# Output-projection tail of the mixer rewritten as a timed event list: new placement of the mixed operands, weight sums accumulated by DMA, DVE and ScalarE order fixed by hand

A Trainium2 kernel in Tile, reviewed for correctness before it was run.

## The reference

~~~python
import math
import jax, jax.numpy as jnp
from jax import lax
import numpy as np
D_MODEL = 1024
BATCH = 1
SEQ = 512
DEPTH = 1
HEAD_DIM = 64
N_DIFF_HEADS = (D_MODEL // 2) // (2 * HEAD_DIM)
N_DIL_HEADS = (D_MODEL // 2) // HEAD_DIM
DIFF_WIDTH = N_DIFF_HEADS * 2 * HEAD_DIM
DIL_WIDTH = N_DIL_HEADS * HEAD_DIM
MIX_WIDTH = DIFF_WIDTH + DIL_WIDTH
D_FF = 256 * ((8 * D_MODEL // 3 + 255) // 256)
DILATED_CONFIGS = ((128, 1), (512, 4), (2048, 16))
NUM_BUCKETS = 32
MAX_DISTANCE = 2048
N_BIAS_COLS = 2 * N_DIFF_HEADS + N_DIL_HEADS
Q_BLOCK = 128
EPS = 1e-6
kernel_name = 'hybrid_diffattn_dilated_macaron'
def rmsnorm(x, g):
    x32 = x.astype(jnp.float32)
    y = x32 * lax.rsqrt(jnp.mean(x32 * x32, axis=-1, keepdims=True) + EPS)
    return (y * g.astype(jnp.float32)).astype(x.dtype)
def swiglu(x, w_gate, w_up, w_down):
    return (jax.nn.silu(x @ w_gate) * (x @ w_up)) @ w_down
def t5_bucket(dist):
    n = jnp.maximum(dist, 0)
    max_exact = NUM_BUCKETS // 2
    nf = jnp.maximum(n, 1).astype(jnp.float32)
    large = max_exact + (jnp.log(nf / max_exact) / math.log(MAX_DISTANCE / max_exact)
                         * (NUM_BUCKETS - max_exact)).astype(jnp.int32)
    large = jnp.minimum(large, NUM_BUCKETS - 1)
    return jnp.where(n < max_exact, n, large)
def lambda_init(layer):
    return 0.8 - 0.6 * math.exp(-0.3 * layer)
def diff_attention(q, k, v, lam, bias_table):
    B, H, _, S, Dh = q.shape
    nb = S // Q_BLOCK
    scale = Dh ** -0.5
    k_pos = jnp.arange(S)
    q_blocks = q.reshape(B, H, 2, nb, Q_BLOCK, Dh).transpose(3, 0, 1, 2, 4, 5)
    v32 = v.astype(jnp.float32)
    table = bias_table.astype(jnp.float32)
    def one_block(args):
        q_blk, start = args
        s = jnp.einsum('bhmqd,bhmkd->bhmqk', q_blk, k).astype(jnp.float32) * scale
        dist = (start + jnp.arange(Q_BLOCK))[:, None] - k_pos[None, :]
        bias = table[t5_bucket(dist)].transpose(2, 0, 1).reshape(H, 2, Q_BLOCK, S)
        s = jnp.where(dist >= 0, s + bias, -jnp.inf)
        p = jax.nn.softmax(s, axis=-1)
        a = p[:, :, 0] - lam * p[:, :, 1]
        return jnp.einsum('bhqk,bhkd->bhqd', a, v32)
    out = lax.map(one_block, (q_blocks, jnp.arange(nb) * Q_BLOCK))
    return out.transpose(1, 2, 0, 3, 4).reshape(B, H, S, 2 * Dh)
def dilated_branch(q, k, v, window, dil, bias_table):
    B, H, S, Dh = q.shape
    W = window // dil
    Ld = S // dil
    nb = -(-Ld // W)
    Lp = nb * W
    scale = Dh ** -0.5
    def regroup(t):
        t = t.reshape(B, H, Ld, dil, Dh).transpose(0, 1, 3, 2, 4)
        t = jnp.pad(t, ((0, 0), (0, 0), (0, 0), (0, Lp - Ld), (0, 0)))
        return t.reshape(B, H, dil, nb, W, Dh)
    def with_prev(t):
        prev = jnp.pad(t, ((0, 0), (0, 0), (0, 0), (1, 0), (0, 0), (0, 0)))[:, :, :, :nb]
        return jnp.concatenate([prev, t], axis=4)
    qg = regroup(q)
    kw = with_prev(regroup(k))
    vw = with_prev(regroup(v))
    s = jnp.einsum('bhrnqd,bhrnkd->bhrnqk', qg, kw).astype(jnp.float32) * scale
    a_idx = jnp.arange(W)[:, None]
    c_idx = jnp.arange(2 * W)[None, :]
    dist = a_idx + W - c_idx
    key_idx = jnp.arange(nb)[:, None, None] * W - W + c_idx[None]
    valid = ((dist >= 0) & (dist <= W))[None] & (key_idx >= 0)
    bias = bias_table.astype(jnp.float32)[t5_bucket(dist * dil)].transpose(2, 0, 1)
    s = jnp.where(valid, s + bias[None, :, None, None], -jnp.inf)
    m = jnp.max(s, axis=-1)
    e = jnp.exp(s - m[..., None])
    l = jnp.sum(e, axis=-1)
    o = jnp.einsum('bhrnqk,bhrnkd->bhrnqd', e, vw.astype(jnp.float32)) / l[..., None]
    def restore(t):
        tail = t.shape[5:]
        t = t.reshape((B, H, dil, Lp) + tail)[:, :, :, :Ld]
        t = jnp.moveaxis(t, 2, 3)
        return t.reshape((B, H, S) + tail)
    return restore(o), restore(m), restore(l)
def dilated_attention(q, k, v, bias_table):
    outs = [dilated_branch(q, k, v, w, d, bias_table) for (w, d) in DILATED_CONFIGS]
    m_all = jnp.stack([br[1] for br in outs])
    l_all = jnp.stack([br[2] for br in outs])
    o_all = jnp.stack([br[0] for br in outs])
    wts = l_all * jnp.exp(m_all - jnp.max(m_all, axis=0, keepdims=True))
    wts = wts / jnp.sum(wts, axis=0, keepdims=True)
    return jnp.sum(wts[..., None] * o_all, axis=0)
def token_mixer(h, w_in, w_out, lq1, lk1, lq2, lk2, subln_gain, rel_bias, layer):
    B, S, _ = h.shape
    proj = h @ w_in
    qa, ka, va, qb, kb, vb = jnp.split(
        proj, [DIFF_WIDTH, 2 * DIFF_WIDTH, 3 * DIFF_WIDTH,
               3 * DIFF_WIDTH + DIL_WIDTH, 3 * DIFF_WIDTH + 2 * DIL_WIDTH], axis=-1)
    qa = qa.reshape(B, S, N_DIFF_HEADS, 2, HEAD_DIM).transpose(0, 2, 3, 1, 4)
    ka = ka.reshape(B, S, N_DIFF_HEADS, 2, HEAD_DIM).transpose(0, 2, 3, 1, 4)
    va = va.reshape(B, S, N_DIFF_HEADS, 2 * HEAD_DIM).transpose(0, 2, 1, 3)
    lam0 = lambda_init(layer)
    f32 = jnp.float32
    lam = (jnp.exp(jnp.sum(lq1.astype(f32) * lk1.astype(f32)))
           - jnp.exp(jnp.sum(lq2.astype(f32) * lk2.astype(f32))) + lam0)
    oa = diff_attention(qa, ka, va, lam, rel_bias[:, :2 * N_DIFF_HEADS])
    oa = rmsnorm(oa, subln_gain) * (1.0 - lam0)
    oa = oa.transpose(0, 2, 1, 3).reshape(B, S, DIFF_WIDTH)
    qb = qb.reshape(B, S, N_DIL_HEADS, HEAD_DIM).transpose(0, 2, 1, 3)
    kb = kb.reshape(B, S, N_DIL_HEADS, HEAD_DIM).transpose(0, 2, 1, 3)
    vb = vb.reshape(B, S, N_DIL_HEADS, HEAD_DIM).transpose(0, 2, 1, 3)
    ob = dilated_attention(qb, kb, vb, rel_bias[:, 2 * N_DIFF_HEADS:])
    ob = ob.transpose(0, 2, 1, 3).reshape(B, S, DIL_WIDTH)
    mixed = jnp.concatenate([oa, ob], axis=-1).astype(h.dtype)
    return mixed @ w_out
def setup_inputs(seed: int = 0) -> dict:
    key = jax.random.key(seed)
    ks = jax.random.split(key, 20)
    f32 = jnp.float32
    nrm = lambda k, shape, scale: jax.random.normal(k, shape, f32) * scale
    gain = lambda k, shape: 1.0 + 0.05 * jax.random.normal(k, shape, f32)
    return {
        'x': jax.random.normal(ks[0], (BATCH, SEQ, D_MODEL), f32),
        'ffn1_norm': gain(ks[1], (DEPTH, D_MODEL)),
        'ffn1_w_gate': nrm(ks[2], (DEPTH, D_MODEL, D_FF), D_MODEL ** -0.5),
        'ffn1_w_up': nrm(ks[3], (DEPTH, D_MODEL, D_FF), D_MODEL ** -0.5),
        'ffn1_w_down': nrm(ks[4], (DEPTH, D_FF, D_MODEL), D_FF ** -0.5),
        'mix_norm': gain(ks[5], (DEPTH, D_MODEL)),
        'w_in': nrm(ks[6], (DEPTH, D_MODEL, 3 * MIX_WIDTH), D_MODEL ** -0.5),
        'lambda_q1': nrm(ks[7], (DEPTH, HEAD_DIM), 0.1),
        'lambda_k1': nrm(ks[8], (DEPTH, HEAD_DIM), 0.1),
        'lambda_q2': nrm(ks[9], (DEPTH, HEAD_DIM), 0.1),
        'lambda_k2': nrm(ks[10], (DEPTH, HEAD_DIM), 0.1),
        'subln_gain': gain(ks[11], (DEPTH, 2 * HEAD_DIM)),
        'w_out': nrm(ks[12], (DEPTH, MIX_WIDTH, D_MODEL), MIX_WIDTH ** -0.5),
        'ffn2_norm': gain(ks[13], (DEPTH, D_MODEL)),
        'ffn2_w_gate': nrm(ks[14], (DEPTH, D_MODEL, D_FF), D_MODEL ** -0.5),
        'ffn2_w_up': nrm(ks[15], (DEPTH, D_MODEL, D_FF), D_MODEL ** -0.5),
        'ffn2_w_down': nrm(ks[16], (DEPTH, D_FF, D_MODEL), D_FF ** -0.5),
        'rel_bias': nrm(ks[17], (NUM_BUCKETS, N_BIAS_COLS), 0.3),
        'final_norm': gain(ks[18], (D_MODEL,)),
    }
def reference(x, ffn1_norm, ffn1_w_gate, ffn1_w_up, ffn1_w_down, mix_norm, w_in,
              lambda_q1, lambda_k1, lambda_q2, lambda_k2, subln_gain, w_out,
              ffn2_norm, ffn2_w_gate, ffn2_w_up, ffn2_w_down, rel_bias, final_norm):
    for layer in range(DEPTH):
        x = x + 0.5 * swiglu(rmsnorm(x, ffn1_norm[layer]),
                             ffn1_w_gate[layer], ffn1_w_up[layer], ffn1_w_down[layer])
        x = x + token_mixer(rmsnorm(x, mix_norm[layer]), w_in[layer], w_out[layer],
                            lambda_q1[layer], lambda_k1[layer], lambda_q2[layer], lambda_k2[layer],
                            subln_gain[layer], rel_bias, layer)
        x = x + 0.5 * swiglu(rmsnorm(x, ffn2_norm[layer]),
                             ffn2_w_gate[layer], ffn2_w_up[layer], ffn2_w_down[layer])
    return rmsnorm(x, final_norm)
_drawn_inputs = setup_inputs
def setup_inputs(seed=0):
    import zlib
    import numpy as np
    out = dict(_drawn_inputs(seed))
    spreads = {}
    factors = {'lambda_k1': 25.056,
     'lambda_q2': 27.944,
     'lambda_k2': 42.028,
     'ffn2_norm': 3.125,
     'lambda_q1': 8.0,
     'mix_norm': 3.91}
    for name, (base, spread) in spreads.items():
        noise = np.random.default_rng([zlib.crc32(name.encode()), seed]).standard_normal(out[name].shape)
        drawn = base * np.exp(spread * noise) if base else spread * noise
        out[name] = __import__('jax').numpy.asarray(drawn.astype(out[name].dtype))
    for name, factor in factors.items():
        out[name] = (out[name] * factor).astype(out[name].dtype)
    return out
~~~

## The kernel before

This version passed the check below.

Parts that the change does not touch are left out, as marked.

~~~python
import heapq
import math
from contextlib import ExitStack
import numpy as np
import concourse.bacc as _bacc
import concourse.bass as bass
import concourse.tile as _tile
from concourse import mybir
from concourse._compat import with_exitstack
from concourse.bass_utils import run_bass_kernel_spmd as _run
from concourse.masks import make_identity
F32 = mybir.dt.float32
F32R = mybir.dt.float32r
I32 = mybir.dt.int32
AF = mybir.ActivationFunctionType
ALU = mybir.AluOpType
AX = mybir.AxisListType
P = 128
S = 512
D = 1024
FF = 2816
KD = D // P
JF = FF // P
HD = 64
NQ = S // P
EPS = 1e-6
LAM0 = 0.8 - 0.6 * math.exp(-0.3 * 0)
NB = 32
MAXD = 2048
RL = 640
BIG = 1.0e30
LAM_MAX = 1.0e30
WARM = 7
DIRECT = (0, 7)
EARLY = (5, 3)
PAIRED = (6, 4)
PLAIN = 6
SEVEN = (("a11", "w", "b11"), ("s3", "z", "t3"), ("s2", "x", "t2"), ("a12", "w", "b21"),
         ("s1", "y", "t1"), ("a22", "x", "t4"), ("s4", "y", "b22"))
LAST_SEVEN = SEVEN[:4] + (SEVEN[5], SEVEN[4], SEVEN[6])
PAIR_SLOTS = ((6, 7, 16, 17, 18, 19, 20), (28, 29, 30, 31, 32, 33, 21),
              (34, 35, 36, 37, 38, 39, 40), (41, 42, 12, 13, 43, 14, 15))
GROUP_SUMS = (((8, 9), (10, 11), (8, 9), (10, 11)), ((8, 9), (10, 11), (0, 1), (2, 3)))
STEP, PLAIN_STEP = 1410, 4080
HS = S // 2
ODD, WIDE = 13, 51
PLACE = 1024 + 64
F32_MAX = 3.4028234e38
PSUM = bass.MemoryType.PSUM
DRAM = bass.MemoryType.DRAM
OFF = [0, 128, 384, 768]
@with_exitstack
def tile_macaron(ctx: ExitStack, tc, xs, xT, wf, wgu1, wst1, wd1, wdg1, wqk, wv, wo, wgu2, wst2, wd2,
                 wdg2, lams, relb, onehot, addc, out):
    nc = tc.nc
    V, A, G, T = nc.vector, nc.scalar, nc.gpsimd, nc.tensor
    ctx.enter_context(tc.manual_schedule(engines={mybir.EngineType.PE}))
    cp = ctx.enter_context(tc.tile_pool(name="cp", bufs=1))
    sl = ctx.enter_context(tc.tile_pool(name="sl", bufs=1))
    tp = ctx.enter_context(tc.tile_pool(name="tp", bufs=2))
    wp = ctx.enter_context(tc.tile_pool(name="wp", bufs=3))
    sp = ctx.enter_context(tc.tile_pool(name="sp", bufs=4))
    pp = ctx.enter_context(tc.tile_pool(name="pp", bufs=4, space=PSUM))
    dp = ctx.enter_context(tc.tile_pool(name="dp", bufs=1, space=DRAM))
    def slot(i, nm, dt=F32):
        return sl.tile([P, S], dt, tag=f"slot{i}", name=nm)
    def mm_bank(nm):
        return pp.tile([P, S], F32, tag="mm", name=nm, bufs=4)
    cp.tile([P, 96], F32, tag="pad", name="pad")
    xh = [cp.tile([P, S], F32R, tag=f"xh{k}", name=f"xh{k}") for k in range(KD)]
    xl = [cp.tile([P, S], F32R, tag=f"xl{k}", name=f"xl{k}") for k in range(KD)]
    sq = cp.tile([P, S], F32, tag="sq", name="sq")
    ones_m = cp.tile([P, P], F32, tag="ones", name="ones_m")
    ident = cp.tile([P, P], F32, tag="ident", name="ident")
    x = [None] + [cp.tile([P, S], F32, tag=f"x{k}", name=f"x{k}")[:] for k in range(1, KD)]
    x0 = sp.tile([P, S + 4 * KD + 1], F32, tag="x0", name="x0", bufs=1)
    sm = x0[:, S:]
    x[0] = x0[:, :S]
    w_all = wp.tile([P, 6 * PLACE], F32R, tag="w", name="w", bufs=1)
# ... lines 80 to 84 left out
    def load_w(src, nm, n=1024, shift=0):
        raw = wp.tile([P, 1024], F32, tag="raw", name=f"raw_{nm}")
# ... lines 87 to 95 left out
    def mm3(po, wh, wl, mh, ml, first, last, on=False):
        T.matmul(po, wh, mh, start=first, stop=False, skip_group_check=on)
        T.matmul(po, wh, ml, start=False, stop=False, skip_group_check=on)
        T.matmul(po, wl, mh, start=False, stop=last, skip_group_check=on)
    def gain(norm, k):
        return sm[:, norm * KD + k:norm * KD + k + 1]
    def split_x(k, norm, h, l, both=False):
        g = gain(norm, k)
        if both:
# ... lines 105 to 112 left out
    def square_x(k):
        if k == 0:
            A.activation(sq[:], x[k], AF.Square)
        else:
            t = tp.tile([P, S], F32, tag="ob", name=f"sqt{k}")
            A.activation(t[:], x[k], AF.Square)
            G.tensor_tensor(sq[:], sq[:], t[:], op=ALU.add)
    def rsqrt_steps(v, n, nm):
        yi = sp.tile([P, n], I32, tag=f"yi{n}", name=f"yi_{nm}", bufs=2)
        t = sp.tile([P, n], F32, tag=f"yt{n}", name=f"yt_{nm}", bufs=2)
# ... lines 123 to 136 left out
    def rstd(nm, res):
        def means():
            ps = pp.tile([P, S], F32, tag="s", name=f"st_{nm}", bufs=2)
# ... lines 140 to 142 left out
            v = sp.tile([P, NQ], F32, tag="nv", name=f"nv_{nm}", bufs=1)
            V.tensor_scalar_add(v[:], ps[:, :NQ], EPS)
            y = rsqrt_small(v[:], NQ, nm)
            col = res["col"] = sp.tile([P, NQ], F32, tag="rcol", name=f"rcol_{nm}", bufs=1)
            V.tensor_copy(col[:], y)
            dg = res["dg"] = tp.tile([P, S], F32, tag="ptb", name=f"dg_{nm}")
            for i in range(NQ):
                V.tensor_scalar_mul(dg[:, i * P:(i + 1) * P], ident[:], col[:, i:i + 1])
        def spread():
            pb = pp.tile([P, S], F32, tag="s", name=f"bc_{nm}", bufs=2)
            T.matmul(pb[:], ones_m[:], res["dg"][:], start=True, stop=True)
            bc = res["bc"] = cp.tile([P, S], F32, tag="rbc", name=f"rbc_{nm}")
            V.tensor_copy(bc[:], pb[:])
        return means, spread
    def ffn(wgu, wst, wd, wdg, n0, n1, norm, early, res, nm, hooks, ended, first=None,
# ... lines 158 to 166 left out
        def gate(j, pg, pu):
            t1 = tp.tile([P, S], F32, tag="ptb", name=f"t1{nm}{j}")
            if j < n0:
# ... lines 170 to 172 left out
                t2 = tp.tile([P, S], F32, tag="ob", name=f"t2{nm}{j}")
# ... lines 174 to 187 left out
        def t_places():
            rows = [tp.tile([P, 5 * HS], F32R, tag=f"pr{p % 2}", name=f"tt{nm}{p}")
                    for p in range(4)]
            more = tp.tile([P, 12 * HS], F32R, tag="tx", name=f"tx{nm}", bufs=1)
# ... lines 192 to 216 left out
        def up(j):
            wh, wl = up_w[j]
            pu = ups[j] = pp.tile([P, S], F32, tag="t", name=f"pu{nm}{j}", bufs=2)
# ... lines 220 to 267 left out
        def load(u):
            raws[u] = []
            whole = [wd[u[1]]] if u[0] == "p" else [rows(u)[0], rows(u)[1][:, 512:]]
            for a in whole:
                t = wp.tile([P, 1024], F32, tag="raw", name=f"raw{len(raws[u])}{nm}{u[0]}")
# ... lines 273 to 282 left out
        def total(t):
            u, o = ops[t]
            r0 = raws[u][0]
            if o[0] == "s2":
                s2 = second[u] = tp.tile([P, S], F32, tag="ob", name=f"s2{nm}{t}")[:]
                V.tensor_tensor(s2, sums[u][0][:], r0[:, :512], op=ALU.add)
            else:
                V.tensor_tensor(second[u], r0[:, 512:], second[u], op=ALU.add)
        def high(t):
            u, o = ops[t]
            if o[0] == "p":
# ... lines 294 to 303 left out
            A.copy(made[t][0], source(t))
        def low(t):
            h, l = made[t]
            V.tensor_tensor(l, source(t), h.bitcast(F32), op=ALU.subtract)
# ... lines 308 to 334 left out
        def product(t):
# ... lines 336 to 345 left out
            if t == begin[u]:
                made[u] = {}
                for b, tag in zip("wxyz", bank_tags(u)):
                    made[u][b] = pp.tile([P, S], F32, tag=tag, name=f"p{b}{u[0]}{nm}{t}",
# ... lines 350 to 370 left out
        def pair_step(t, u, o, banks):
# ... lines 372 to 374 left out
            def silu(r, c, p, scale=1.0):
                if r not in g.setdefault(j, {}):
                    g[j][r] = tp.tile([P, S], F32, tag="ptb", name=f"g{r}{nm}{j}")
# ... lines 378 to 400 left out
            else:
# ... lines 402 to 409 left out
                elif o == "s4":
                    put(t, mul, g0[:, right], py, g0[:, right])
                    kept(j, t - STEP, t - 3 * STEP, t)
        def kept(j, t1, t0, t2):
            g0, g1 = g[j][0], g[j][1]
            def cast(o, a):
                A.copy(o, a)
            def rest(o, a, h):
                V.tensor_tensor(o, a, h.bitcast(F32), op=ALU.subtract)
            def parts(t, h, l, a):
                put(t, cast, h, a)
                put(t + STEP, rest, l, a, h)
# ... lines 422 to 468 left out
            at(n + 4 * STEP + late, 1, t1_rest)
        def down_step(t, u, o, banks):
            _, group, m = u
            pw, px, py, pz = (banks[b] for b in "wxyz")
# ... lines 473 to 540 left out
        for j in range(j0, n1):
# ... lines 542 to 545 left out
            if j == 2 and first is not None:
                pg, pu = [pp.tile([P, S], F32, tag="t", name=f"p{c}{nm}2", bufs=2) for c in "gu"]
# ... lines 548 to 573 left out
    few = sp.tile([P, 10], F32, tag="few", name="few", bufs=1)
# ... lines 575 to 577 left out
    warm = pp.tile([P, S], F32, tag="s", name="warm", bufs=2)
    for i in range(WARM):
        T.matmul(warm[:, :P], ones_m[:], ones_m[:], start=True, stop=True)
    heads = [[mm_bank(f"p{c}a{j}") for c in "gu"] for j in range(2)]
    sqts = {}
    early = early_x("a")
    def add_square(k):
        V.tensor_tensor(sq[:], sq[:], sqts[k][:], op=ALU.add)
    with tc.manual_schedule(engines={mybir.EngineType.DVE, mybir.EngineType.Activation}):
        for t in range(4):
            raw = wp.tile([P, 1024], F32, tag="raw", name=f"raw_f{t}")
            h, l = w_place()
            for kk in range(2):
                k = 2 * t + kk
                if k == 0:
                    nc.sync.dma_start(x0[:], xs)
                else:
                    nc.sync.dma_start(x[k], xT[(k - 1) * P:k * P, :])
                pieces = [(0, 256), (256, 512)] if k == 0 else [(kk * 512, kk * 512 + 512)]
                for c0, c1 in pieces:
                    nc.sync.dma_start(raw[:, c0:c1], wf[t, :, c0:c1])
                split_x(k, 0, early[0][k], early[1][k], k == 0)
                for c0, c1 in pieces:
                    split_w(raw, h, l, c0, c1)
                if k == 0:
                    square_x(0)
                else:
                    sqts[k] = slot(4 + k, f"sqt{k}")
                    A.activation(sqts[k][:], x[k], AF.Square)
                if k > 1:
                    add_square(k - 1)
                for j in range(2):
                    for c in range(2):
                        o = kk * 512 + (2 * j + c) * P
                        mm3(heads[j][c][:], h[:, o:o + P], l[:, o:o + P],
                            early[0][k][:], early[1][k][:], k == 0, k == KD - 1)
        add_square(KD - 1)
    firsts = [(j, *heads[j]) for j in range(2)]
    make_identity(nc, ident)
    dt_ = dp.tile([16, RL], F32, name="bias_rows")
    bias_in = []
    def bias_load():
        oh = tp.tile([P, 1280], F32, tag="pr0", name="oh")[:NB, :RL]
        nc.gpsimd.dma_start(oh, onehot)
        rb = tp.tile([P, 1280], F32, tag="pr0", name="rb")[:NB, :16]
        nc.gpsimd.dma_start(rb, relb)
        ac = tp.tile([P, 1280], F32, tag="pr1", name="ac")[:16, :RL]
        nc.gpsimd.dma_start(ac, addc)
        bias_in.extend([oh, rb, ac])
    def bias_rows():
        oh, rb, ac = bias_in
        bv = tp.tile([P, 1280], F32, tag="pr1", name="bv")[:16, :RL]
        for c0 in (0, 320):
            pb = pp.tile([P, S], F32, tag="s", name=f"pbias{c0}", bufs=2)
            T.matmul(pb[:16, :320], rb, oh[:, c0:c0 + 320], start=True, stop=True)
            V.tensor_tensor(bv[:, c0:c0 + 320], ac[:, c0:c0 + 320], pb[:16, :320],
                            op=ALU.subtract)
        nc.gpsimd.dma_start(dt_[:], bv)
    def strip(h, i):
        b = slot(8 + i, f"strip{h}")
        ap = dt_[h:h + 1, :]
        nc.sync.dma_start(b[:], bass.AP(tensor=ap.tensor, offset=ap.offset,
                                        ap=[[1, P], [1, S]]))
        return b
# ... lines 642 to 644 left out
    def squared(m, t, put):
# ... lines 646 to 649 left out
        def square():
            sqt[0] = tp.tile([P, S], F32, tag="ptb", name=f"sqd{m}")
            A.activation(sqt[0][:], x[m], AF.Square)
        put(t + STEP, square)
        put(t + 2 * STEP, lambda: V.tensor_tensor(sq[:], sq[:], sqt[0][:], op=ALU.add))
    def to_mixer(m, t, put):
        g = gain(1, m)
        put(t + STEP, lambda: A.activation(xh[m][:], x[m], AF.Copy, scale=g))
        squared(m, t, put)
        put(t + 2 * STEP, lambda: V.scalar_tensor_tensor(xl[m][:], x[m], g, xh[m][:].bitcast(F32),
                                                  op0=ALU.mult, op1=ALU.subtract))
    ffn(wgu1, wst1, wd1, wdg1, EARLY[0], PAIRED[0], 0, early, n1, "a", {(2, 2): spread}, to_mixer,
        firsts, (bias_load, bias_rows))
    lt = tp.tile([P, S], F32, tag="ob", name="lt")[:, :4 * HD].rearrange("p (a d) -> p a d", a=4)
    nc.gpsimd.dma_start(lt.rearrange("p a d -> p (a d)"), lams.to_broadcast([P, 4 * HD]))
    lp = tp.tile([P, S], F32, tag="ob", name="lp")[:, :2 * HD].rearrange("p (a d) -> p a d", a=2)
    V.tensor_tensor(lp, lt[:, 0:2, :], lt[:, 2:4, :], op=ALU.mult)
    ls = sp.tile([P, 2], F32, tag="lme", name="ls", bufs=1)
# ... lines 668 to 671 left out
    V.tensor_tensor(keep[:], nlam[:], nlam[:], op=ALU.subtract)
    V.tensor_scalar(nlam[:], nlam[:], LAM_MAX, -LAM_MAX, op0=ALU.min, op1=ALU.max)
    V.tensor_tensor(nlam[:], nlam[:], keep[:], op=ALU.add)
    V.tensor_scalar_mul(kap[:], nlam[:], -1.0)
    V.tensor_tensor(kap[:], kap[:], nlam[:], op=ALU.max)
    V.tensor_scalar_max(kap[:], kap[:], 1.0)
    V.reciprocal(kap[:], kap[:])
# ... lines 679 to 684 left out
    def put(t, rank, f, *a):
        at.setdefault(t, []).append((rank, f, a))
    units, chunks = [], []
    held = {}
    def unit(src, nm, shift=0):
        units.append((src, nm, 1024, shift))
        return len(units) - 1
    loaded, ready, later = {}, {}, []
    def load(n):
        if n < len(units) and n not in loaded:
            loaded[n] = load_w(*units[n])
            ready[n] = loaded[n][1:]
    def high(n, c):
        raw, h, l = loaded[n]
        A.copy(h[:, c:c + 512], raw[:, c:c + 512])
    def low(n, c):
        raw, h, l = loaded[n]
        V.tensor_tensor(l[:, c:c + 512], raw[:, c:c + 512], h[:, c:c + 512].bitcast(F32),
                        op=ALU.subtract)
    def prep(n, now=False):
        if n >= len(units):
            return
        load(n)
        for c in (0, 512):
            if now:
                split_w(*loaded[n], c, c + 512)
            else:
                later.append((lambda c=c: high(n, c), lambda c=c: low(n, c)))
    def ahead(n):
        prep(n + 2)
        load(n + 3)
        return ready[n]
    vt = {}
    def v_chunks(qr):
# ... lines 719 to 721 left out
        def chunk(c):
# ... lines 723 to 725 left out
            if kh == 0:
                st[i] = mm_bank(f"pv{qr}{i}")
            po = st[i][:, :256]
            wh, wl = ready[us[kh]]
            xs = slice(i * P, (i + 1) * P)
            if c == 0:
                T.matmul(po[:, :P], xh[0][:, xs], wh[:, :P], start=True, stop=True)
            for k in range(4 * kh, 4 * kh + 4):
                o = (k % 4) * 256
                T.matmul(po, xh[k][:, xs], wh[:, o:o + 256], start=k == 0, stop=False)
                T.matmul(po, xl[k][:, xs], wh[:, o:o + 256], start=False, stop=False)
                T.matmul(po, xh[k][:, xs], wl[:, o:o + 256], start=False, stop=k == KD - 1)
            if kh == 1:
                if hf == 0:
                    vt[vi, i] = slot(vi * 4 + i, f"v{vi}{i}")
                A.activation(vt[vi, i][:, hf * 256:hf * 256 + 256], po, AF.Copy,
                             scale=held["col"][:, i:i + 1])
            if c == (3 if qr == 0 else 7):
                ahead(us[1])
        return [lambda c=c: chunk(c) for c in range(2 * NQ)]
    qk = {}
    lo, hi = slice(0, 64), slice(64, 128)
    def qk_chunks(u):
        us = [unit(wqk[u, hf], f"qk{u}{hf}") for hf in range(2)]
        st = {}
        def chunk(k):
            if k == 0:
                st["pq"] = mm_bank(f"pq{u}")
                st["pk"] = mm_bank(f"pk{u}")
            wh, wl = ahead(us[k // 4]) if k % 4 == 0 else ready[us[k // 4]]
            for c, pt in ((0, st["pq"]), (1, st["pk"])):
                o = (k % 4) * 256 + c * P
                mm3(pt[:], wh[:, o:o + P], wl[:, o:o + P], xh[k][:], xl[k][:],
                    k == 0, k == KD - 1)
        def tiles():
            b0 = 31 + (u % 2) * 6
            qk[u] = [slot(b0 + i, f"{n}{u}", F32R)
                     for i, n in enumerate(("q0", "q1", "k0", "k1", "l0", "l1"))]
            return qk[u]
        def scaled():
            tq = st["tq"] = slot(28, f"tq{u}")
            tk = st["tk"] = slot(30, f"tk{u}")
            V.scalar_tensor_tensor(tq[:], st["pq"][:], -(HD ** -0.5), held["bc"][:],
                                   op0=ALU.mult, op1=ALU.mult)
# ... lines 770 to 778 left out
        def evac_k():
            q0, q1, k0, k1, l0, l1 = qk[u]
            tq, tk = st["tq"], st["tk"]
            def other_half(t, a, b):
                nc.sync.dma_start(t[b, :].bitcast(F32), t[a, :].bitcast(F32))
            other_half(k0, lo, hi)
            other_half(k1, hi, lo)
# ... lines 786 to 795 left out
                V.tensor_tensor(qx[b, :], tq[a, :], qx[a, :].bitcast(F32), op=ALU.subtract)
                A.copy(kx[a, :], tk[a, :])
                A.copy(kx[b, :], tk[a, :])
                V.tensor_tensor(lx[a, :], tk[a, :], kx[a, :].bitcast(F32), op=ALU.subtract)
            for a, b, lx in ((lo, hi, l0), (hi, lo, l1)):
                A.copy(lx[b, :], lx[a, :].bitcast(F32))
        e = 8 * plan.index(f"q{u}") + 7
        if u == 7:
            put(e, 11, scaled)
            put(e + 1, 2.5, evac_now)
        elif u in DIRECT:
            put(e, 11, evac_now)
        else:
            put(e, 11, evac_q)
            put(e + 1, 11, evac_k)
        return [lambda k=k: chunk(k) for k in range(KD)]
    mh, ml, whole, mixed = [None] * KD, [None] * KD, {}, [None] * 4
    WHOLE = (29, 43, 24, 25, 26, 27, 29, 43)
    TURN = ((68, 70), (76, 78), (99, 101))
    def mixed_t(p):
        if p == 0:
            o = [slot(i, f"tm{i}", F32R)[:] for i in range(4)]
        elif p == 1:
            t = tp.tile([P, 12 * HS], F32R, tag="tx", name="txm", bufs=1)
            o = [t[:, i * S:(i + 1) * S] for i in range(4)]
        else:
            n = "xh" if p == 2 else "xl"
            o = [cp.tile([P, S], F32R, tag=f"{n}{i}", name=f"tm{n}{i}")[:] for i in range(4)]
        t0, t1 = whole[2 * p], whole[2 * p + 1]
        u0, u1 = slice(0, HS), slice(HS, S)
        V.tensor_tensor(t0[:, u0], t0[:, u0], t0[:, u1], op=ALU.subtract)
        V.tensor_tensor(t0[:, u1], t1[:, u1], t0[:, u1], op=ALU.subtract)
        V.scalar_tensor_tensor(t1[:, u1], t1[:, u1], -1.0, t0[:, u0],
                               op0=ALU.mult, op1=ALU.subtract)
        V.scalar_tensor_tensor(t1[:, u0], t1[:, u1], -1.0, t1[:, u0],
                               op0=ALU.mult, op1=ALU.subtract)
        A.copy(o[0], t0[:])
        A.copy(o[1], t1[:])
        b = mixed[p] = {"b11": (mh[2 * p][:, u0], ml[2 * p][:, u0])}
        for n, u in (("b21", u0), ("b22", u1)):
            b[n] = mh[2 * p + 1][:, u], ml[2 * p + 1][:, u]
        for n, i, u in (("t1", 0, u0), ("t3", 0, u1), ("t4", 1, u0), ("t2", 1, u1)):
            b[n] = o[i][:, u], o[2 + i][:, u]
        def rests():
            for i, t in enumerate((t0, t1)):
                V.tensor_tensor(o[2 + i], t[:], o[i].bitcast(F32), op=ALU.subtract)
        return rests
    def attention(u, s):
        diff = u < 4
        st = {}
        def begin():
            st["b"] = [strip(2 * u + m, (u % 2) * 2 + m) for m in range(2)]
            st["pr"] = [tp.tile([P, 1280], F32, tag=f"pr{m}", name=f"pr{u}{m}") for m in range(2)]
            t = sp.tile([P, 9, NQ], F32, tag="mx", name=f"small{u}", bufs=3)
            for i, n in enumerate(("mx", "ls", "rl")):
                st[n] = t[:, 2 * i:2 * i + 2, :]
            for i, n in enumerate(("cc", "cs", "ss")):
                st[n] = t[:, 6 + i, :]
        def score(m, i):
            q0, q1, k0, k1, l0, l1 = qk[u]
            qs, ks, ls = ((q0, k0, l0), (q1, k1, l1))[m]
            w = (i + 1) * P
            n = max(w, 256)
            ps = pp.tile([P, S], F32, tag="s", name=f"sc{u}{m}{i}", bufs=2)
            qi = slice(i * P, (i + 1) * P)
            T.matmul(ps[:, :n], qs[:, qi], ks[:, :n], start=True, stop=False)
            T.matmul(ps[:, :n], qs[:, qi], ls[:, :n], start=False, stop=True)
            pi = st["pr"][m][:, OFF[i]:OFF[i] + w]
            V.tensor_tensor_reduce(out=pi, in0=ps[:, :w], in1=st["b"][m][:, w - 1::-1],
                                   op0=ALU.add, op1=ALU.min, scale=1.0, scalar=3.0e38,
                                   accum_out=st["mx"][:, m, i:i + 1])
            A.activation(pi, pi, AF.Exp, scale=-1.0, bias=st["mx"][:, m, i:i + 1],
                         accum_out=st["ls"][:, m, i:i + 1])
        def combine(i):
# ... lines 870 to 878 left out
        def turn(m, i):
            w = (i + 1) * P
            pt = pp.tile([P, S], F32, tag="t", name=f"pt{u}{m}{i}", bufs=2)
# ... lines 882 to 884 left out
            ptb = tp.tile([P, S], F32, tag="ptb", name=f"ptb{u}{m}{i}", bufs=2)
# ... lines 886 to 890 left out
        def values(m, i):
            if "po" not in st:
                st["po"] = mm_bank(f"po{u}")
                st["po3"] = st["po"][:].rearrange("p (i d) -> p i d", i=NQ)
            d0, dn = (0, P) if diff else (m * HD, HD)
# ... lines 896 to 899 left out
        def squares():
            ob_ = tp.tile([P, S], F32, tag="ob", name=f"ob{u}")
            ob = st["ob"] = ob_[:].rearrange("p (i d) -> p i d", i=NQ)
            if diff:
                V.tensor_scalar_mul(st["cs"][:], st["rl"][:, 0, :], kap[:])
                for i in range(NQ):
                    A.activation(ob[:, i, :], st["po3"][:, i, :], AF.Square,
                                 scale=st["cs"][:, i:i + 1], accum_out=st["ss"][:, i:i + 1])
        def mean():
            f = st["f"] = sp.tile([P, NQ, 1], F32, tag="f", name=f"f{u}", bufs=2)
# ... lines 910 to 913 left out
            st["y"], st["rs"] = rsqrt_steps(ss[:], NQ, f"a{u}")
        def scale(a=0, b=NQ):
            po3, ob = st["po3"][:, a:b], st["ob"][:, a:b]
            if diff:
# ... lines 918 to 925 left out
        def finish():
            ot = pp.tile([P, S], F32, tag="t", name=f"ot{u}", bufs=2)
            for i in range(NQ):
                T.transpose(ot[:, i * P:(i + 1) * P], st["ob"][:, i, :], ident[:])
            h = mh[u] = slot(12 + 2 * u, f"mh{u}", F32R)
            l = ml[u] = slot(13 + 2 * u, f"ml{u}", F32R)
            if diff:
                A.activation(h[:], ot[:], AF.Copy, scale=sub8[:])
            else:
                A.copy(h[:], ot[:])
            st["ot"] = ot
        def finish_whole():
            w = whole[u] = slot(WHOLE[u], f"mx{u}")
            if diff:
                A.activation(w[:], st["ot"][:], AF.Copy, scale=sub8[:])
            else:
                A.copy(w[:], st["ot"][:])
# ... lines 943 to 951 left out
        step = 1 if quick else 2
        tv = max(s + (2 if quick else 5 if diff else 4), v_end[u])
        for i in range(NQ):
            for m in range(2):
# ... lines 956 to 966 left out
        if diff:
            put(e + 1, 7, mean)
            for j in range(4):
                put(e + 2 + j // 2, 8, lambda j=j: st["rs"][j]())
            e += 4
        if quick:
            put(e - 1, 13, scale, 0, NQ - 1)
            put(e, 9, scale, NQ - 1, NQ)
        else:
            put(e, 7, scale)
        put(e + (0 if quick else 2), 11 if quick else 3, finish)
        if u == 6:
            put(e + 2, 9, finish_low)
        else:
            put(e + (0 if quick else 3), 12 if quick else 8, finish_low)
        put(e + (0 if quick else 3), 12.1 if quick else 9, finish_whole)
        if u % 2:
            p, rests = u // 2, []
            t0, t1 = TURN[p] if p < 3 else (e, e)
            put(t0, 12.5, lambda: rests.append(mixed_t(p)))
            put(t1, 12.6, lambda: rests[0]())
    for w in plan:
        chunks += (qk_chunks if w[0] == "q" else v_chunks)(int(w[1]))
        if w[0] == "q":
            attention(int(w[1]), len(chunks) + (3 if w == "q7" else 4 if w == "q0" else 5))
    WO = 3
    wo_units = [unit(wo[m], f"wo{m}") for m in range(KD)]
    wo_ps = {}
    def wo_mm(m, ks):
        wh, wl = ready[wo_units[m]]
        for k in ks:
            o = k * P
            mm3(wo_ps[m][:], wh[:, o:o + P], wl[:, o:o + P], mh[k][:], ml[k][:],
                k == 0, k == KD - 1)
    def wo_chunk(m, c):
        if c == 0:
            if m + 2 < WO:
                prep(wo_units[m] + 2)
            wo_ps[m] = mm_bank(f"pwo{m}")
        wo_mm(m, range(2 * c, 2 * c + 2))
    for m in range(WO):
        chunks += [lambda m=m, c=c: wo_chunk(m, c) for c in range(3)]
    chunks += [lambda m=m: wo_mm(m, [KD - 2]) for m in range(WO)]
    means, spread = rstd("n2", held)
    put(3, 9, means)
    put(10, 9, spread)
    load(0)
    load(1)
    load(2)
    prep(0, True)
    prep(1, True)
    with tc.manual_schedule(engines={mybir.EngineType.PE, mybir.EngineType.DVE,
                                     mybir.EngineType.Activation}):
        lows = []
        for t in range(max(len(chunks), max(at) + 1)):
            evs = sorted(at.get(t, []), key=lambda e: e[0])
            for r, f, a in evs:
                if r < 10:
                    f(*a)
            if t < len(chunks):
                chunks[t]()
            for r, f, a in evs:
                if r >= 10:
                    f(*a)
            if lows:
                lows.pop(0)()
            if later:
                hi_, lo_ = later.pop(0)
                hi_()
                lows.append(lo_)
        assert not later
        for f in lows:
            f()
    def wo_end(m):
        V.tensor_tensor(x[m], wo_ps[m][:], x[m], op=ALU.add)
        split_x(m, 2, early[0][m], early[1][m])
        square_x(m)
    sums, second = {}, {}
    for i, m in enumerate((WO + 1, WO + 3)):
        sums[m], second[m] = [], slot(4 + i, f"s2wo{m}")
        a11, a21, a22 = wo[m][:, :512], wo[m + 1][:, :512], wo[m + 1][:, 512:]
        for j, (a, b) in enumerate(((a21, a22), (a11, a21))):
            t = slot(32 + 2 * i + j, f"swo{m}_{j}")
            nc.sync.dma_start(t[:], a)
            nc.gpsimd.dma_start(t[:], b, accum_op=ALU.add)
            sums[m].append(t)
    early = early_x("b")
    for m in range(WO):
        wo_mm(m, [KD - 1])
    prep(wo_units[WO], True)
    for m in range(WO):
        wo_end(m)
    seq = [(m, o) for m in range(WO + 1, KD, 2) for o in SEVEN]
    raws, made, banks, half = {}, {}, {}, []
    def load_pair(m):
        raws[m] = []
        for a in (wo[m], wo[m + 1][:, 512:]):
            t = wp.tile([P, 1024], F32, tag="raw", name=f"raw_wo{m}_{len(raws[m])}")
            nc.sync.dma_start(t[:, :a.shape[-1]], a)
            raws[m].append(t)
    def piece(t):
        m, (o, _, _) = seq[t]
        r0 = raws[m][0]
        if o == "s2":
            V.tensor_tensor(second[m][:], sums[m][0][:], r0[:, :512], op=ALU.add)
        elif o == "s4":
            V.tensor_tensor(second[m][:], r0[:, 512:], second[m][:], op=ALU.add)
        if not half:
            h, l = w_place(ODD)
            half.extend([(h[:, :512], l[:, :512]), (h[:, 512:], l[:, 512:])])
        h, l = made[t] = half.pop(0)
        a = {"a11": r0[:, :512], "a12": r0[:, 512:], "a22": raws[m][1][:, :512],
             "s1": sums[m][0][:], "s3": sums[m][1][:], "s2": second[m][:], "s4": second[m][:]}[o]
        A.copy(h, a)
        V.tensor_tensor(l, a, h.bitcast(F32), op=ALU.subtract)
    def product(t):
        m, (o, bank, block) = seq[t]
        h, l = made.pop(t)
        if o == "a11":
            tags = ("t", "s", "s", "t") if m == WO + 1 else ("mm",) * 4
            banks.update((n, pp.tile([P, S], F32, tag=g, name=f"pv{n}wo{m}",
                                     bufs=4 if g == "mm" else 2)[:, :HS])
                         for n, g in zip("wxyz", tags))
        if t == 0:
            T.matmul(banks["w"][:, :P], h[:, :P], mixed[0]["b11"][0][:, :P],
                     start=True, stop=False, skip_group_check=True)
        seeded = o not in ("a11", "s3")
        for p in range(4):
            c = slice(p * P, (p + 1) * P)
            mm3(banks[bank], h[:, c], l[:, c], *mixed[p][block], not seeded and p == 0, p == 3,
                seeded)
    def settle(t):
        m, (o, bank, _) = seq[t]
        ps = banks[bank]
        left, right = slice(0, HS), slice(HS, S)
        p7 = held["bc"][:, left]
        def add(k, c, f, a):
            V.scalar_tensor_tensor(x[k][:, c], a, f, x[k][:, c], op0=ALU.mult, op1=ALU.add)
        if o == "a11":
            A.copy(banks["x"], ps)
        elif o == "s3":
            A.copy(p7, ps)
            add(m + 1, left, -1.0, p7)
            add(m + 1, right, -1.0, p7)
        elif o == "s2":
            A.copy(banks["y"], ps)
        elif o == "a12":
            add(m, left, 1.0, ps)
        elif o == "s1":
            add(m + 1, right, -1.0, ps)
        elif o == "a22":
            add(m + 1, left, -1.0, ps)
        else:
            add(m, right, 1.0, ps)
        if o in ("a22", "s4"):
            k = m + (o == "a22")
            split_x(k, 2, early[0][k], early[1][k])
            square_x(k)
    wo_ps[WO] = mm_bank(f"pwo{WO}")
    wo_mm(WO, range(4))
    load_pair(WO + 1)
    for t in range(2):
        piece(t)
    wo_mm(WO, range(4, KD))
    wo_end(WO)
    for t in range(len(seq)):
        if t == 5:
            load_pair(WO + 3)
        if t + 2 < len(seq):
            piece(t + 2)
        product(t)
        settle(t)
    for i in range(4):
        xh[i], xl[i] = [cp.tile([P, S], F32R, tag=f"{n}{i}", name=f"{n}b{i}") for n in ("xh", "xl")]
    G.memset(eps[:], EPS)
    fin = {}
    def last(t, o, put):
        left, right = slice(0, HS), slice(HS, S)
        if o == "s3":
            fin["sq"] = [slot(4 + i, f"sql{i}") for i in range(2)]
        q6, q7 = fin["sq"]
        for name, n, q, c in (("a12", KD - 2, q6, left), ("a22", KD - 1, q7, left),
                              ("s1", KD - 1, q7, right), ("s4", KD - 2, q6, right)):
            if o == name:
                put(t, A.activation, q[:, c], x[n][:, c], AF.Square)
        if o == "s3":
            put(t, A.activation, root[:], eps[:], AF.Sqrt)
        elif o == "s1":
            put(t, final_means, 0)
        elif o == "s4":
            put(t, final_end)
    def final_means(hh):
        ps = pp.tile([P, S], F32, tag="mm", name=f"st_n4{hh}", bufs=4)
        n = NQ // 2
        for i in range(n):
            c = slice((hh * n + i) * P, (hh * n + i + 1) * P)
            for q, src in enumerate((sq, *fin["sq"])):
                T.matmul(ps[:, i:i + 1], src[:, c], ones_d[:, 0:1], start=q == 0, stop=q == 2)
        y = sp.tile([P, n], F32, tag="yt4", name=f"ly{hh}", bufs=2)
        t = sp.tile([P, n], F32, tag="mx", name=f"lt{hh}", bufs=3)
# ... lines 1167 to 1171 left out
        dg = fin["dg", hh] = tp.tile([P, S], F32, tag="ptb", name=f"dgl{hh}")
        for i in range(n):
            V.tensor_scalar_mul(dg[:, i * P:(i + 1) * P], ident[:], y[:, i:i + 1])
    def final_spread(hh):
        pb = fin["pb", hh] = pp.tile([P, S], F32, tag="mm", name=f"bcl{hh}", bufs=4)
        T.matmul(pb[:, :HS], ones_m[:], fin["dg", hh][:, :HS], start=True, stop=True)
    def final_out(hh, pairs):
        c = slice(hh * HS, (hh + 1) * HS)
        pb = fin["pb", hh]
        for g2 in pairs:
            y = cp.tile([P, S], F32, tag=f"xh{hh * 4 + g2}", name=f"y{hh}{g2}")
            y2 = y[:].rearrange("p (m q) -> p m q", m=2)
            for j in range(2):
# ... lines 1185 to 1187 left out
                if hh == 1 and g2 == KD // 2 - 1:
                    nc.sync.dma_start(out[m * P:(m + 1) * P, c], y2[:, j, :])
            if hh == 0 or g2 < KD // 2 - 1:
                nc.sync.dma_start(
                    out[2 * g2 * P:(2 * g2 + 2) * P, c].rearrange("(m p) q -> p m q", p=P), y2)
    def final_end():
# ... lines 1194 to 1200 left out
    means, spread = rstd("n3", n3)
    ffn(wgu2, wst2, wd2, wdg2, EARLY[1], PAIRED[1], 2, early, n3, "b",
        {(0, 4): means, (0, 7): spread}, squared, last=last)
_INS = ["xs", "xT", "wf", "wgu1", "wst1", "wd1", "wdg1", "wqk", "wv", "wo", "wgu2", "wst2", "wd2", "wdg2",
        "lams", "relb", "onehot", "addc"]
_OUT_SHAPE = [D, S]
# ... lines 1207 to 1214 left out
def _shape_constants():
    d = np.arange(RL) - (P - 1)
    b = _bucket(d)
    ok = (d >= 0) & (d < S)
    onehot = ((np.arange(NB)[:, None] == b[None, :]) & ok[None, :]).astype(np.float32)
    mult = ((d <= 128) * 1 + (d % 4 == 0) * 1 + (d % 16 == 0) * 1) * ok
    addc = np.zeros((16, RL), np.float32)
# ... lines 1222 to 1224 left out
def kernel(x, ffn1_norm, ffn1_w_gate, ffn1_w_up, ffn1_w_down, mix_norm, w_in,
# ... lines 1226 to 1252 left out
    wv = np.ascontiguousarray(np.stack([va, vb]).reshape(2, 2, 4, P, 2, 256)
                              .transpose(0, 4, 1, 3, 2, 5)).reshape(4, 2, P, 1024)
    gcol = lambda g: a(g).reshape(KD, P).T
    smalls = np.concatenate([gcol(ffn1_norm), gcol(mix_norm), gcol(ffn2_norm), gcol(final_norm),
                             a(subln_gain).reshape(P, 1)], axis=1)
# ... lines 1258 to 1262 left out
    arrays = {
# ... lines 1264 to 1271 left out
        "wv": wv,
        "wo": wo_tiles(a(w_out[0])),
        "wgu2": np.ascontiguousarray(pair_tiles(a(ffn2_w_gate[0]), a(ffn2_w_up[0]))[:PAIRED[1]]),
        "wst2": block_tiles(ffn2_w_gate[0], ffn2_w_up[0], PAIRED[1]),
# ... lines 1276 to 1284 left out
    args = [nc.dram_tensor(n + "_dram", arrays[n].shape, mybir.dt.from_np(arrays[n].dtype),
                           kind="ExternalInput").ap() for n in _INS]
    args.append(nc.dram_tensor("out_0_dram", _OUT_SHAPE, F32, kind="ExternalOutput").ap())
    with _tile.TileContext(nc) as tc:
        tile_macaron(tc, *args)
    r = _run(nc, [{n + "_dram": arrays[n] for n in _INS}], core_ids=[0])
    return np.ascontiguousarray(r.results[0]["out_0_dram"].T).reshape(1, S, D)
~~~

## The change

The tail of the `wo` product, from the last k-step of the first three row blocks through the two seven-product groups, becomes one list of timed events traced in sorted order, with DVE and ScalarE held to that order. All four weight sums (`s1` to `s4`) are now built by accumulating DMAs, which takes the additions off DVE. Weight splitting, products, evacuations and the split of x for the second FFN are spread so that TensorE does not wait. The third mixed pair is transformed earlier, in tiles that free sooner, and the fourth moves into the tail.

~~~diff
--- before.py
+++ after.py
@@ -810,18 +810,18 @@
             put(e + 1, 11, evac_k)
         return [lambda k=k: chunk(k) for k in range(KD)]
     mh, ml, whole, mixed = [None] * KD, [None] * KD, {}, [None] * 4
     WHOLE = (29, 43, 24, 25, 26, 27, 29, 43)
-    TURN = ((68, 70), (76, 78), (99, 101))
+    TURN = ((68, 70), (76, 78), (93, 95))
     def mixed_t(p):
         if p == 0:
             o = [slot(i, f"tm{i}", F32R)[:] for i in range(4)]
         elif p == 1:
             t = tp.tile([P, 12 * HS], F32R, tag="tx", name="txm", bufs=1)
             o = [t[:, i * S:(i + 1) * S] for i in range(4)]
         else:
-            n = "xh" if p == 2 else "xl"
-            o = [cp.tile([P, S], F32R, tag=f"{n}{i}", name=f"tm{n}{i}")[:] for i in range(4)]
+            o = [cp.tile([P, S], F32R, tag=f"{n}{2 * p - 4 + i}", name=f"tm{n}{p}{i}")[:]
+                 for n in ("xh", "xl") for i in range(2)]
         t0, t1 = whole[2 * p], whole[2 * p + 1]
         u0, u1 = slice(0, HS), slice(HS, S)
         V.tensor_tensor(t0[:, u0], t0[:, u0], t0[:, u1], op=ALU.subtract)
         V.tensor_tensor(t0[:, u1], t1[:, u1], t0[:, u1], op=ALU.subtract)
@@ -981,11 +981,11 @@
             put(e + (0 if quick else 3), 12 if quick else 8, finish_low)
         put(e + (0 if quick else 3), 12.1 if quick else 9, finish_whole)
         if u % 2:
             p, rests = u // 2, []
-            t0, t1 = TURN[p] if p < 3 else (e, e)
-            put(t0, 12.5, lambda: rests.append(mixed_t(p)))
-            put(t1, 12.6, lambda: rests[0]())
+            if p < 3:
+                put(TURN[p][0], 12.5, lambda: rests.append(mixed_t(p)))
+                put(TURN[p][1], 12.6, lambda: rests[0]())
     for w in plan:
         chunks += (qk_chunks if w[0] == "q" else v_chunks)(int(w[1]))
         if w[0] == "q":
             attention(int(w[1]), len(chunks) + (3 if w == "q7" else 4 if w == "q0" else 5))
@@ -1040,46 +1040,42 @@
     def wo_end(m):
         V.tensor_tensor(x[m], wo_ps[m][:], x[m], op=ALU.add)
         split_x(m, 2, early[0][m], early[1][m])
         square_x(m)
-    sums, second = {}, {}
+    sums = {}
     for i, m in enumerate((WO + 1, WO + 3)):
-        sums[m], second[m] = [], slot(4 + i, f"s2wo{m}")
-        a11, a21, a22 = wo[m][:, :512], wo[m + 1][:, :512], wo[m + 1][:, 512:]
-        for j, (a, b) in enumerate(((a21, a22), (a11, a21))):
-            t = slot(32 + 2 * i + j, f"swo{m}_{j}")
-            nc.sync.dma_start(t[:], a)
-            nc.gpsimd.dma_start(t[:], b, accum_op=ALU.add)
-            sums[m].append(t)
+        a11, a12, a21, a22 = [wo[m + j // 2][:, j % 2 * 512:j % 2 * 512 + 512] for j in range(4)]
+        for n, j, parts in (("s3", 32 + 2 * i, (a11, a21)), ("s2", 4 + 2 * i, (a21, a22, a11)),
+                            ("s1", 33 + 2 * i, (a21, a22)), ("s4", 5 + 2 * i, (a21, a22, a11, a12))):
+            t = sums[m, n] = slot(j, f"{n}wo{m}")
+            nc.sync.dma_start(t[:], parts[0])
+            for a in parts[1:]:
+                nc.gpsimd.dma_start(t[:], a, accum_op=ALU.add)
     early = early_x("b")
-    for m in range(WO):
-        wo_mm(m, [KD - 1])
-    prep(wo_units[WO], True)
-    for m in range(WO):
-        wo_end(m)
     seq = [(m, o) for m in range(WO + 1, KD, 2) for o in SEVEN]
-    raws, made, banks, half = {}, {}, {}, []
+    raws, made, banks, half, evs = {}, {}, {}, [], []
+    def put(t, f, *a):
+        evs.append((t, len(evs), f, a))
     def load_pair(m):
         raws[m] = []
         for a in (wo[m], wo[m + 1][:, 512:]):
             t = wp.tile([P, 1024], F32, tag="raw", name=f"raw_wo{m}_{len(raws[m])}")
             nc.sync.dma_start(t[:, :a.shape[-1]], a)
             raws[m].append(t)
-    def piece(t):
+    def part(t):
         m, (o, _, _) = seq[t]
         r0 = raws[m][0]
-        if o == "s2":
-            V.tensor_tensor(second[m][:], sums[m][0][:], r0[:, :512], op=ALU.add)
-        elif o == "s4":
-            V.tensor_tensor(second[m][:], r0[:, 512:], second[m][:], op=ALU.add)
+        return {"a11": r0[:, :512], "a12": r0[:, 512:], "a22": raws[m][1][:, :512]}.get(
+            o, sums[m, o][:] if (m, o) in sums else None)
+    def piece_high(t):
         if not half:
             h, l = w_place(ODD)
             half.extend([(h[:, :512], l[:, :512]), (h[:, 512:], l[:, 512:])])
-        h, l = made[t] = half.pop(0)
-        a = {"a11": r0[:, :512], "a12": r0[:, 512:], "a22": raws[m][1][:, :512],
-             "s1": sums[m][0][:], "s3": sums[m][1][:], "s2": second[m][:], "s4": second[m][:]}[o]
-        A.copy(h, a)
-        V.tensor_tensor(l, a, h.bitcast(F32), op=ALU.subtract)
+        made[t] = half.pop(0)
+        A.copy(made[t][0], part(t))
+    def piece_low(t):
+        h, l = made[t]
+        V.tensor_tensor(l, part(t), h.bitcast(F32), op=ALU.subtract)
     def product(t):
         m, (o, bank, block) = seq[t]
         h, l = made.pop(t)
         if o == "a11":
@@ -1117,26 +1113,50 @@
         elif o == "a22":
             add(m + 1, left, -1.0, ps)
         else:
             add(m, right, 1.0, ps)
+    def early_high(k):
+        A.activation(early[0][k][:], x[k], AF.Copy, scale=gain(2, k))
+    def early_low(k):
+        V.scalar_tensor_tensor(early[1][k][:], x[k], gain(2, k), early[0][k][:].bitcast(F32),
+                               op0=ALU.mult, op1=ALU.subtract)
+    def add_mixed(m):
+        V.tensor_tensor(x[m], wo_ps[m][:], x[m], op=ALU.add)
+    def third():
+        wo_ps[WO] = mm_bank(f"pwo{WO}")
+        wo_mm(WO, range(KD))
+    wo3, last_t = wo_units[WO], []
+    load(wo3)
+    put(-0.5, load_pair, WO + 1)
+    put(-0.4, lambda: [wo_mm(m, [KD - 1]) for m in range(WO)])
+    for i, c in enumerate((0, 512)):
+        put(0.1 + i, high, wo3, c)
+        put(0.2 + i, low, wo3, c)
+    put(0.3, lambda: last_t.append(mixed_t(3)))
+    put(2.0, third)
+    put(4.0, lambda: last_t[0]())
+    put(9.0, load_pair, WO + 3)
+    for k, t in ((0, 4.5), (1, 5.0), (2, 5.5), (3, 8.2)):
+        put(t, add_mixed, k)
+        put(t + 0.6, early_high, k)
+        put(t + 0.8, square_x, k)
+        put(12.2 + 1.4 * k, early_low, k)
+    start = [7.5 + 1.36 * i for i in range(len(seq) + 1)]
+    for i, (m, (o, _, _)) in enumerate(seq):
+        free = (1.4, 2.1, 7.55)[i // 2] if i < 6 else start[i // 2 * 2 - 4] + 0.05
+        t = max(free, start[i] - 4.1)
+        put(t, piece_high, i)
+        put(t + 0.3, piece_low, i)
+        put(start[i], product, i)
+        put(start[i + 1] + 0.02, settle, i)
         if o in ("a22", "s4"):
-            k = m + (o == "a22")
-            split_x(k, 2, early[0][k], early[1][k])
-            square_x(k)
-    wo_ps[WO] = mm_bank(f"pwo{WO}")
-    wo_mm(WO, range(4))
-    load_pair(WO + 1)
-    for t in range(2):
-        piece(t)
-    wo_mm(WO, range(4, KD))
-    wo_end(WO)
-    for t in range(len(seq)):
-        if t == 5:
-            load_pair(WO + 3)
-        if t + 2 < len(seq):
-            piece(t + 2)
-        product(t)
-        settle(t)
+            k, t = m + (o == "a22"), start[i + 1]
+            put(t + 0.6, early_high, k)
+            put(t + 0.7, square_x, k)
+            put(t + 2.5, early_low, k)
+    with tc.manual_schedule(engines={mybir.EngineType.DVE, mybir.EngineType.Activation}):
+        for _, _, f, a in sorted(evs, key=lambda e: e[:2]):
+            f(*a)
     for i in range(4):
         xh[i], xl[i] = [cp.tile([P, S], F32R, tag=f"{n}{i}", name=f"{n}b{i}") for n in ("xh", "xl")]
     G.memset(eps[:], EPS)
     fin = {}
~~~

## The check

The check is the build for the chip, then a run in the instruction-level simulator with its race detector on. The run must end, and the outputs must be finite and agree with the reference within bounds. The ways it can end:

A. it passes
B. a data race: two accesses to the same memory (SBUF, PSUM or DRAM) that nothing orders, a PSUM bank conflict among them
C. a semaphore race: a wait that different increments can meet, or an increment or clear that is not ordered with a wait and can change what the wait sees
D. deadlock or hang: instructions wait on each other for ever, whether the build finds the cycle, the simulator stops, or the run times out
E. NaN or inf turns up in an output or on the way
F. wrong values: finite, but they differ from the reference by more than the check allows
G. a read of memory that was never written or still holds another tile's data, or an access out of bounds
H. the build refuses the kernel: no space, an operand or instruction that the hardware rules do not allow, or a check of the builder such as low-precision accumulation
I. the chip stops the program with an error

## The review, before the run

**Weight sums.** With `a11, a12, a21, a22` cut from `wo[m]` and `wo[m+1]`, the new parts give s3 = a11+a21, s2 = a21+a22+a11, s1 = a21+a22 and s4 = s2+a12. These are the same sums as before. Copy and accumulates on one tile are chained by write-after-write tracking. Slots 4–7 held the dilated values, last read by `values` of unit 7, and slots 32–35 held unit 6's q/k. All are free by then.

**Mixed operands.** Pair 2 takes xh0, xh1, xl0, xl1 at chunk 93. If q7 ends the plan, these were last read at chunks 88 and 89. Pair 3 takes the 2 and 3 tiles. The union is still xh0–3 and xl0–3, which matches the later reallocation. `plan` is not shown, but 93 looks late enough for `finish_whole` of unit 5.

**Raw buffers.** There are three: wo3, then the two of `load_pair(4)`. `load_pair(6)` needs wo3's (done at 1.2) and one of m=4's, the earlier of which is done at 7.78. Its first reader is `piece_high(7)` at 12.92. No cycle.

**Weight places.** Pieces 6 and 7 reuse the place of pieces 0 and 1, whose last product is at 8.86. The write is at 11.56. Later pairs follow the same pattern.

**PSUM tags.** `pwo3` takes the fourth "mm" bank while pwo0–2 are live. The m=6 group needs all four "mm" banks. The last `add_mixed` is at 8.2 and product 7 is at 17.02, so they come free.

**Seeding.** Banks x and y are seeded by `A.copy` and then accumulated with start false. As the Trainium skill's page "PSUM — Partial Sum Buffer" says, such a matmul adds only where an earlier matmul left the bit set. The former tenants wrote at least 256 columns, so this holds as before.

**Order of product and settle.** This is the real change. Previously each trip ran `product(t)` and then `settle(t)`. Now there is `put(start[i], product, i)` and `put(start[i + 1] + 0.02, settle, i)`, so `settle(i)` is traced after `product(i+1)`.

Within one group this is sound:
- `settle(0)` at 8.88 seeds x before product 2 at 10.22.
- `settle(2)` at 11.60 seeds y before product 4 at 12.94.
- `settle(4)` at 14.32 reads y before product 6 at 15.66 adds to it.

**The group boundary is not sound.** Product 7 is the `a11` of m=6, at start[7] = 7.5 + 1.36·7 = 17.02. It executes `banks.update(...)` with four new "mm" tiles under the same keys "wxyz". `settle(6)` is the `s4` of m=4 and runs at 17.04.

It takes `ps = banks[bank]` when called, and `bank` is "y". It therefore gets the m=6 y tile instead of the "s" bank in which product 6 accumulated. `banks` is keyed by letter only, and neither `product` nor the head of `settle` was changed to remember the group.

At that point the new y tile has no writer. Its first write is `A.copy(banks["y"], ps)` in `settle(9)`, at 21.12. So `add(m, right, 1.0, ps)` reads 256 columns of a tile that nothing has written, in a bank whose bytes came from one of the pwo tiles.

The simulator should refuse that read. If it were let through, the right half of x[4] would be wrong by a whole product term and would carry into the second FFN. Dependency tracking cannot help, because the code names the wrong tile. A builder refusal of a read before any write is the main alternative.

**Least trusted place:** `settle(6)` after product 7's `banks.update`.

Chances: A 4%, B 2%, C 1%, D 6%, E 3%, F 7%, G 67%, H 9%, I 1%.

Forecast: G.

## The result

The version read memory that it had not written, or went out of bounds.

~~~text
RuntimeError: Attempt to read data for psum tensor pvywo6_6634 (id: 292) accessed memory that's potentially conflicting with
  - pwo3_6457 (line 68, id: 285)
~~~

## The repair

A later version passed the same check. Against the failing version:

~~~diff
--- before.py
+++ after.py
@@ -1031,22 +1031,18 @@
             if lows:
                 lows.pop(0)()
             if later:
                 hi_, lo_ = later.pop(0)
                 hi_()
                 lows.append(lo_)
         assert not later
         for f in lows:
             f()
-    def wo_end(m):
-        V.tensor_tensor(x[m], wo_ps[m][:], x[m], op=ALU.add)
-        split_x(m, 2, early[0][m], early[1][m])
-        square_x(m)
     sums = {}
     for i, m in enumerate((WO + 1, WO + 3)):
         a11, a12, a21, a22 = [wo[m + j // 2][:, j % 2 * 512:j % 2 * 512 + 512] for j in range(4)]
         for n, j, parts in (("s3", 32 + 2 * i, (a11, a21)), ("s2", 4 + 2 * i, (a21, a22, a11)),
                             ("s1", 33 + 2 * i, (a21, a22)), ("s4", 5 + 2 * i, (a21, a22, a11, a12))):
             t = sums[m, n] = slot(j, f"{n}wo{m}")
             nc.sync.dma_start(t[:], parts[0])
             for a in parts[1:]:
                 nc.gpsimd.dma_start(t[:], a, accum_op=ALU.add)
@@ -1074,44 +1070,44 @@
         A.copy(made[t][0], part(t))
     def piece_low(t):
         h, l = made[t]
         V.tensor_tensor(l, part(t), h.bitcast(F32), op=ALU.subtract)
     def product(t):
         m, (o, bank, block) = seq[t]
         h, l = made.pop(t)
         if o == "a11":
             tags = ("t", "s", "s", "t") if m == WO + 1 else ("mm",) * 4
-            banks.update((n, pp.tile([P, S], F32, tag=g, name=f"pv{n}wo{m}",
-                                     bufs=4 if g == "mm" else 2)[:, :HS])
-                         for n, g in zip("wxyz", tags))
+            banks[m] = {n: pp.tile([P, S], F32, tag=g, name=f"pv{n}wo{m}",
+                                   bufs=4 if g == "mm" else 2)[:, :HS]
+                        for n, g in zip("wxyz", tags)}
         if t == 0:
-            T.matmul(banks["w"][:, :P], h[:, :P], mixed[0]["b11"][0][:, :P],
+            T.matmul(banks[m]["w"][:, :P], h[:, :P], mixed[0]["b11"][0][:, :P],
                      start=True, stop=False, skip_group_check=True)
         seeded = o not in ("a11", "s3")
         for p in range(4):
             c = slice(p * P, (p + 1) * P)
-            mm3(banks[bank], h[:, c], l[:, c], *mixed[p][block], not seeded and p == 0, p == 3,
+            mm3(banks[m][bank], h[:, c], l[:, c], *mixed[p][block], not seeded and p == 0, p == 3,
                 seeded)
     def settle(t):
         m, (o, bank, _) = seq[t]
-        ps = banks[bank]
+        ps = banks[m][bank]
         left, right = slice(0, HS), slice(HS, S)
         p7 = held["bc"][:, left]
         def add(k, c, f, a):
             V.scalar_tensor_tensor(x[k][:, c], a, f, x[k][:, c], op0=ALU.mult, op1=ALU.add)
         if o == "a11":
-            A.copy(banks["x"], ps)
+            A.copy(banks[m]["x"], ps)
         elif o == "s3":
             A.copy(p7, ps)
             add(m + 1, left, -1.0, p7)
             add(m + 1, right, -1.0, p7)
         elif o == "s2":
-            A.copy(banks["y"], ps)
+            A.copy(banks[m]["y"], ps)
         elif o == "a12":
             add(m, left, 1.0, ps)
         elif o == "s1":
             add(m + 1, right, -1.0, ps)
         elif o == "a22":
             add(m + 1, left, -1.0, ps)
         else:
             add(m, right, 1.0, ps)
     def early_high(k):
~~~

## Which parts matter

Each of these was run through the same check:

- only the part of the repair at lines 1040 to 1043 (from `def wo_end(m):`) of the failing version: read memory that it had not written, or went out of bounds, as before
- the repair without its part at lines 1040 to 1043 (from `def wo_end(m):`) of the failing version: passed the check

## Why

The fault is in two lines that the change left alone, together with one that it added. `product` opens a group by rebinding the shared dictionary: `banks.update((n, pp.tile(...)) for n, g in zip("wxyz", tags))`. `settle` fetches its tile when it is called: `ps = banks[bank]`. The keys are only the letters, so both groups use the same four.

Before the change, the loop called `product(t)` and then `settle(t)`. Every settle therefore ran before the next group could rebind the letters. The change schedules `put(start[i], product, i)` and `put(start[i + 1] + 0.02, settle, i)`, so `settle(i)` is called just after `product(i+1)`.

`SEVEN` has seven entries, so `seq` positions 0 to 6 are the m=4 group and 7 to 13 the m=6 group. With `start[i] = 7.5 + 1.36 * i`, `product` of 7 is an `a11` and runs at 17.02. It rebinds w, x, y and z to new "mm" tiles.

`settle` of 6 runs at 17.04. Its entry is `("s4", "y", "b22")` of m=4, whose sum product 6 left in a tile of tag "s". `banks["y"]` now names the m=6 tile.

That tile has no writer yet. Its first write is `A.copy(banks["y"], ps)` in `settle` of 9, at start[10] + 0.02 = 21.12. So `add(m, right, 1.0, ps)` reads an unwritten tile whose bytes still belong to the earlier tenant of that "mm" bank. The message names exactly this pair: reader's tile `pvywo6_6634`, owner `pwo3_6457`. In the printed code no other read of the m=6 y tile precedes its first write.

The mistake is made while the Python code is traced. The engines' timing plays no part, and dependency tracking cannot correct it, because the instruction is recorded against the wrong tile.

The repair keys the tiles by group. It writes `banks[m] = {...}` and reads `banks[m][bank]`, with `banks[m]["w"]`, `["x"]` and `["y"]` in the other places. `settle` of 6 then reads the m=4 tile that product 6 filled. Dependency tracking sees that read, so the tile stays held until the read is done. This cures the fault: the right sum reaches `x[4]`, and the late settle is kept.

Removing `wo_end` has nothing to do with it. Both calls printed in the old version were deleted by the change, so the definition was dead. That part alone fails as before, and the repair without it passes. The changes to `banks` are therefore enough. They were run together, and no subset of them was run.

Calling `settle(i)` just before `product(i+1)` should also avoid the wrong lookup (not run). It would bring back the old call order.

The message does not name the reading instruction. That it is the `add` of `settle` 6 comes from the order of calls, not from the tool.

## On a chip

Yes, by the code: the program names the wrong bank, so the right half of `x[4]` would receive bytes left there by an earlier product instead of the sum that product 6 completed. The PSUM page says that nothing resets the data in PSUM within a process, and it names no error for reading such leftover data, so a chip would probably finish with wrong output. This was not run on a chip.

## The review in hindsight

The forecast was right, and so was the cause. The step that decided it was to work out call times across the group boundary, 17.02 for product 7 and 17.04 for `settle(6)`, and to notice that `banks.update(...)` reuses the same letters while `ps = banks[bank]` is looked up only when the call is made.

The review found the same shift harmless inside a group by checking each seed against the next use. It then did not extend that verdict to the boundary.

It left the former owner open as "one of the pwo tiles". The message says `pwo3`, which the review had already listed as the fourth "mm" bank.

Its clearances of raw buffers, weight places, mixed operands and seeding agree with the later version, which keeps those parts, apart from the added key in the seeding lines, and passes.

## What to carry to other kernels

When a change delays a consumer past the next producer call, list every Python name that the consumer looks up at call time and check whether the call now in between rebinds it. The boundary between two groups is where a dictionary keyed only by role can go wrong, even when every step inside a group is sound. Tile's tracking orders accesses to the tile that the code names, so it cannot repair a lookup that returns the wrong tile. Key such tables by group.
